# A change to a kernel

A Trainium2 kernel in Tile. Each change is traced through the code before it is run; then its result is given, and at the end why.

## The inputs

From the reference program:

~~~python
D_MODEL = 1024
BATCH = 1
SEQ = 256
DEPTH = 2
N_MIXERS = 2
N_HGRN_LAYERS = (DEPTH + 1) // 2
N_DSA_LAYERS = DEPTH // 2
HGRN_EXPAND = 128
HGRN_HEADS = D_MODEL // HGRN_EXPAND
HGRN_DK = HGRN_EXPAND
HGRN_DV = D_MODEL // HGRN_HEADS
HGRN_CHUNK = 32
ATT_HEADS = 16
ATT_HEAD_DIM = D_MODEL // ATT_HEADS
ATT_KV_HEADS = 2
ATT_GROUP = ATT_HEADS // ATT_KV_HEADS
IDX_HEADS = 8
IDX_HEAD_DIM = 64
TOPK_MAX = 256
Q_BLOCK = 128
DSA_SPLITS = (ATT_HEADS * ATT_HEAD_DIM, ATT_KV_HEADS * ATT_HEAD_DIM, ATT_KV_HEADS * ATT_HEAD_DIM,
              IDX_HEADS * IDX_HEAD_DIM, IDX_HEAD_DIM, IDX_HEADS)
DSA_IN_WIDTH = sum(DSA_SPLITS)
REL_BUCKETS = 32
REL_MAX_DIST = 128
D_FF = 2816
CONV_WIDTH = 3
EPS = 1e-6
NEG_BIG = -1e30
TINY = 1e-30
N_EVEN = (DEPTH + 1) // 2
N_ODD = DEPTH // 2
N_NORMS = 6
D_FF_2 = ((8 * D_MODEL // 3 + 127) // 128) * 128
FFN_RES = 0.5
SB_HEADS = 8
SB_HEAD_DIM = 64
SB_WIDTH = SB_HEADS * SB_HEAD_DIM
SB_BLOCK = 128
CONV_CH = D_MODEL // 2
def setup_inputs(seed=0):
    out = dict(first_inputs(seed))
    for name, value in second_inputs(seed + 1).items():
        if name != "x":
            out[name + "_2"] = value
    return out
def setup_inputs(seed=0):
    import zlib
    import numpy as np
    out = dict(_drawn_inputs(seed))
    spreads = {}
    factors = {'gla_b_gate_2': 8.0}
    for name, (base, spread) in spreads.items():
        noise = np.random.default_rng([zlib.crc32(name.encode()), seed]).standard_normal(out[name].shape)
        drawn = base * np.exp(spread * noise) if base else spread * noise
        out[name] = __import__('jax').numpy.asarray(drawn.astype(out[name].dtype))
    for name, factor in factors.items():
        out[name] = (out[name] * factor).astype(out[name].dtype)
    return out
~~~

## The kernel

This version passes the check below. Parts that the changes do not touch are left out, as marked.

~~~python
from contextlib import ExitStack
import numpy as np
import concourse.bass as bass
import concourse.tile as tile
from concourse import mybir
from concourse._compat import with_exitstack
F32 = mybir.dt.float32
F32R = mybir.dt.float32r
I32 = mybir.dt.int32
AF = mybir.ActivationFunctionType
OP = mybir.AluOpType
AX = mybir.AxisListType
PSUM = bass.MemoryType.PSUM
D = 1024
T = 256
# ... lines 16 to 26 left out
def _param_cols():
    off = 0
    for name, n in (
# ... lines 30 to 32 left out
        ("conv_dw_w_2", 124), ("conv_dw_b_2", 4), ("conv_ln_g_2", 4), ("conv_ln_b_2", 4),
# ... lines 34 to 39 left out
class Weights:
    def __init__(self, nc, ctx, tc, chunks, raw_bufs=3, bufs=4, ahead=3):
        self.nc = nc
        self.chunks = chunks
        self.raw_pool = ctx.enter_context(tc.tile_pool(name="wraw", bufs=raw_bufs))
        self.pool = ctx.enter_context(tc.tile_pool(name="wsplit", bufs=bufs))
        self.raw_bufs = raw_bufs
        self.ahead = ahead
        self.raw = {}
# ... lines 49 to 52 left out
        self.pool_cols = 0
# ... lines 54 to 58 left out
            t = self.raw_pool.tile([128, CW], F32, tag="raw", name=f"raw{c}")
# ... lines 60 to 62 left out
    def _queue(self):
# ... lines 64 to 67 left out
        while self.n_raw <= c:
            self._load()
        hi = self.pool.tile([128, CW], F32R, tag="whi", name=f"whi{c}")
        lo = self.pool.tile([128, CW], F32R, tag="wlo", name=f"wlo{c}")
        self.out[c] = (hi, lo)
        for i in range(2):
            self.pieces.append((c, i))
    def _low(self):
        if not self.open:
            return
        (c, i, pool_cols), self.open = self.open, None
        nc = self.nc
        hi, lo = self.out[c]
        raw = self.raw[c]
        n = self.chunks[c].shape[-1] // 2
        a = i * n
        if pool_cols and n > pool_cols:
            b = a + pool_cols
            nc.gpsimd.tensor_tensor(lo[:, a:b], raw[:, a:b], hi[:, a:b].bitcast(F32), OP.subtract)
            a = b
        b = (i + 1) * n
        nc.vector.tensor_tensor(lo[:, a:b], raw[:, a:b], hi[:, a:b].bitcast(F32), OP.subtract)
        if i == 1:
            self.raw.pop(c)
            self._load()
    def piece(self):
        if not self.pieces:
            return
        self._low()
        c, i = self.pieces.pop(0)
        n = self.chunks[c].shape[-1] // 2
        s = slice(i * n, (i + 1) * n)
        self.nc.scalar.activation(self.out[c][0][:, s], self.raw[c][:, s], AF.Copy)
        self.open = (c, i, self.pool_cols)
    def flush(self, low=False):
        while self.pieces:
            self.piece()
        if low:
            self._low()
    def catch_up(self):
        while self.pieces and self.pieces[0][0] <= self.pos + 1:
            self.piece()
        self._low()
    def start(self):
        for c in range(self.raw_bufs):
            t = self.raw[c] = self.raw_pool.tile([128, CW], F32, tag="raw", name=f"raw{c}")
            for s in (slice(0, CW // 2), slice(CW // 2, CW)) if c == 0 else (slice(0, CW),):
                self.nc.sync.dma_start(t[:, s], self.chunks[c][:, s])
                yield
        self.n_raw = self.raw_bufs
    def get(self):
        c = self.pos
        self.pos += 1
        while self.n_split <= c:
            self._queue()
        while self.pieces and self.pieces[0][0] <= c:
            self.piece()
        if self.open and self.open[0] <= c:
            self._low()
        self._queue()
        return self.out.pop(c)
@with_exitstack
def kernel_body(ctx: ExitStack, tc: tile.TileContext, a: dict, out: bass.AP, stop=None, dbg=None):
    nc = tc.nc
    ctx.enter_context(tc.manual_schedule())
    V, S, G, PE = nc.vector, nc.scalar, nc.gpsimd, nc.tensor
# ... lines 134 to 140 stand in the diff
        w = a[name]
        for i in idx:
            w = w[i]
        for c in range(w.shape[0]):
            chunks.append(w[c])
    add("hgrn_in"); add("hgrn_out")
    add("up", 0); add("down", 0)
    add("dsa_in"); add("dsa_v"); add("dsa_q"); add("dsa_out")
    add("up", 1); add("down", 1)
    for l in range(2):
        add("f1_in", l); add("f1_out", l)
        if l == 0:
            add("hyb_in"); add("hyb_out")
        else:
            add("gla_g"); add("gla_in"); add("gla_out")
        add("f2_in", l); add("f2_out", l)
    hT = st.tile([128, NK, T], F32, name="hT")
    xh = st.tile([128, NK, T], F32R, name="xh")
    xl = st.tile([128, NK, T], F32R, name="xl")
    par = cp.tile([128, NPAR], F32, name="par")
    W = Weights(nc, ctx, tc, chunks)
    start = W.start()
    nc.sync.dma_start(par[:, :8], a["par"][:, :8])
    next(start)
    for b in range(0, NK, 2):
        nc.sync.dma_start(hT[:, b:b + 2], a["x"][:, b:b + 2])
    next(start)
    next(start)
    nc.sync.dma_start(par[:, 8:], a["par"][:, 8:])
    ident = cp.tile([128, 128], F32, name="ident")
    nc.sync.dma_start(ident, a["ident"])
    for _ in start:
        pass
    W._queue()
    ones = cp.tile([128, 128], F32, name="ones")
    V.memset(ones, 1.0)
    def pcol(name, i=0, n=1):
        o = PARAMS[name][0] + i
        return par[:, o:o + n]
    g2 = cp.tile([128, 96], F32, name="g2")
    def post_gain(l, i):
        return g2[:, (l * 6 + i) * 8:(l * 6 + i + 1) * 8]
    class Stat:
        def __init__(self):
            self.n = 0
        def add(self, src, last=False, scale=1.0):
            if self.n == 0:
                self.acc = sm.tile([128, T], F32, tag="acc", name="acc", bufs=2)
                self.parts = [self.acc]
                S.activation(self.acc, src, AF.Square, scale=scale)
            else:
                sq = sm.tile([128, T], F32, tag="sq", name="sq", bufs=3)
                S.activation(sq, src, AF.Square, scale=scale)
                if last:
                    self.parts.append(sq)
                else:
                    G.tensor_tensor(self.acc, self.acc, sq, OP.add)
            self.n += 1
        def all(self, src, buf):
# ... lines 200 to 203 left out
            G.tensor_tensor(buf[:, 0:2], buf[:, 0:2], buf[:, 2:4], OP.add)
# ... lines 205 to 207 left out
        def sums(self):
            pss = [axp.tile([128, 512], F32, tag="ax", name="ps_st") for _ in range(2)]
# ... lines 210 to 228 left out
        if diag:
            dg = sm.tile([128, 2, 128], F32, tag="dg2", name="dg2", bufs=2)
            for i in range(w):
                c = slice(i, i + 1)
                V.tensor_scalar(t["u"][:, c], t["t"][:, c], t["r"][:, c], 1.5, OP.mult, OP.add)
            for i in range(w):
                c = slice(i, i + 1)
                V.tensor_scalar(dg[:, i], ident, t["u"][:, c], t["z"][:, c], OP.mult, OP.mult)
            V.tensor_tensor(t["y"], t["u"], t["z"], OP.mult)
            return t["y"], dg
        V.tensor_tensor(t["u"], t["t"], t["r"], OP.mult)
        V.scalar_tensor_tensor(t["y"], t["u"], 1.5, t["z"], OP.add, OP.mult)
        return t["y"]
    def spread(dg):
        ps = axp.tile([128, 512], F32, tag="ax", name="ps_sp")
        for tt in range(2):
            PE.matmul(ps[:, tt * 128:(tt + 1) * 128], ones, dg[:, tt], start=True, stop=True)
        return ps[:, :T]
    def spread_copy(ps):
        rb = sm.tile([128, T], F32, tag="rb", name="rb", bufs=2)
        S.activation(rb, ps, AF.Copy)
        return rb
    class Scale:
        def __init__(self, stat, begun=None, by_block=False):
            self.stat, self.begun, self.by_block = stat, begun, by_block
        def find(self):
            self.stat.finish()
            self.y = self.stat.y
        def found(self):
            self.rb = spread_copy(spread(self.stat.dg))
    class FinalScale:
        def __init__(self, stat, stat2, norm):
            self.stat, self.stat2, self.norm = stat, stat2, norm
            self.begun, self.by_block = None, False
        def find(self):
            self.stat.finish()
            r = self.stat.y
            t = sm.tile([128, 2], F32, tag="rr", name="rr", bufs=1)
            for i, ps in enumerate(self.stat2.sums()):
                V.tensor_scalar(t[:, i:i + 1], ps, r[:, i:i + 1], r[:, i:i + 1], OP.mult, OP.mult)
            y = rstd([t], 2, D)
            self.y = sm.tile([128, 2], F32, tag="ry", name="ry", bufs=1)
            V.tensor_tensor(self.y, y, r, OP.mult)
            self.dg = sm.tile([128, 2, 128], F32, tag="dg2", name="dg2", bufs=2)
            for i in range(2):
                V.tensor_scalar(self.dg[:, i], ident, self.y[:, i:i + 1], None, OP.mult)
        def found(self):
            self.rb = spread_copy(spread(self.dg))
            rp = spread(self.stat.dg)
            for i in range(NK):
                V.scalar_tensor_tensor(hT[:, i], hT[:, i], self.norm[:, i:i + 1], rp, OP.mult, OP.mult)
    def split_x(kb, gain):
        S.activation(xh[:, kb], hT[:, kb], AF.Copy, scale=gain[:, kb:kb + 1])
        V.scalar_tensor_tensor(xl[:, kb], hT[:, kb], gain[:, kb:kb + 1], xh[:, kb].bitcast(F32), OP.mult, OP.subtract)
# ... lines 283 to 290 stand in the diff
        def work(b, ps):
            g = evac(b, ps[:, 0]) if single else evac(b - 1, ps)
            if lag:
                next(g)
                for _ in range(2):
                    if b < nch * tiles // nk - 1:
                        W.piece()
                    step(behind)
                behind.append(g)
            else:
                for _ in g:
                    W.piece()
        c0 = 0
        if first or lead:
            slow = first and first.by_block
            c0 = min(nch, 2) if nk * 2 == tiles else 1
            nb = tiles * c0 // nk
            b0 = 0
            ws, pss = [], []
            if first and first.begun:
                w, t, joined = first.begun
                later.append([3, joined])
                ws, pss, b0 = [w], [t], 1
            while len(ws) < c0:
                ws.append(W.get())
            while 2 * len(pss) < nb:
                pss.append(mm_tile())
            early = first and not first.begun and not slow
            order = [(k, b, q) for q in ((0, 2), (1,)) for k in range(nk) for b in range(b0, nb)]
            if slow:
                order = [(k, b, (0, 2, 1)) for b in range(nb) for k in range(nk)]
            for k, b, q in order:
                if early and b == b0 and q == (1,) and k in (0, 6):
                    (first.found if k else first.find)()
                c, j = divmod(b * nk + k, tiles)
                for qq in q:
                    PE.matmul(pss[b // 2][:, b % 2], ws[c][qq == 2][:, j * 128:(j + 1) * 128], (ml if qq == 1 else mh)[:, k],
                              start=k == 0 and qq == 0 and (b % 2 == 0 or b == b0),
                              stop=k == nk - 1 and qq == 1 and (b % 2 == 1 or b == nb - 1))
            W.catch_up()
            if first:
                if not early:
                    later.extend(([1, first.find], [3, first.found]))
            for i, t in enumerate(pss):
                b = 2 * i + (not single)
                later.append([(1 if early else 3) + i, lambda b=b, t=t: work(b, t)])
        for c in range(c0, nch):
            hi, lo = W.get()
            if last:
                W.flush(low=True)
            for n, (j, q) in enumerate((j, q) for j in range(tiles) for q in (0, 1, 2)):
                b, k = divmod(c * tiles + j, nk)
                if k == 0 and q == 0 and (single or b % 2 == 0):
                    ps = mm_tile()
                PE.matmul(ps[:, 0 if single else b % 2], (lo if q == 2 else hi)[:, j * 128:(j + 1) * 128], (ml if q == 1 else mh)[:, k],
                          start=k == 0 and q == 0, stop=k == nk - 1 and q == 2)
                if n % 12 == 11:
                    tick()
                if k == nk - 1 and q == 2 and (single or b % 2 == 1):
                    work(b, ps)
                if n % 24 == 23:
# ... lines 352 to 359 stand in the diff
            hi, lo = W.get()
            kk, half = divmod(c, 2)
            if c == 2:
                drain(sides)
                evac, finish = after()
            if c == 2 or kk and gain is None:
                W.pool_cols = 512
                W.flush(low=True)
            for j in range(16):
                b, k = divmod(j, 4)
                b += half * 4
                o = pss[b // 2][:, b % 2]
                w = slice(j * 128, (j + 1) * 128)
                PE.matmul(o, hi[:, w], oh[kk][:, k], start=kk == 0 and k == 0 and b % 2 == 0, stop=False)
                PE.matmul(o, hi[:, w], ol[kk][:, k], start=False, stop=False)
                PE.matmul(o, lo[:, w], oh[kk][:, k], start=False, stop=kk == 1 and k == 3 and b % 2 == 1)
                if k == 3:
                    step(sides)
                    if not kk and gain is not None:
                        split_x(b, gain)
                    if kk and b % 2:
                        for _ in evac(b - 1, pss[b // 2]):
                            pass
            if c < 2:
                W.flush(low=c == 1)
        return finish()
    later = []
    def tick():
        for x in list(later):
            x[0] -= 1
            if x[0] <= 0:
                later.remove(x)
                x[1]()
    def run_a(nch, evac, sides=()):
        for c in range(nch):
            hi, lo = W.get()
            ps = mm_tile()
            for tt in range(2):
                o = ps[:, tt]
                for k in range(NK):
                    w = slice(k * 256, (k + 1) * 256)
                    x = slice(tt * 128, (tt + 1) * 128)
                    PE.matmul(o, xh[:, k, x], hi[:, w], start=k == 0, stop=False)
                    PE.matmul(o, xh[:, k, x], lo[:, w], start=False, stop=False)
                    PE.matmul(o, xl[:, k, x], hi[:, w], start=False, stop=k == NK - 1)
                    if k % 4 == 3:
                        tick()
                if tt == 1:
                    for _ in evac(c, ps):
                        W.piece()
                step(sides)
            W.flush()
    def step(sides):
        for s in list(sides):
            if next(s, "end") == "end":
                sides.remove(s)
    def drain(sides):
        while sides:
            step(sides)
    def staggered(gens):
        live = []
        gens = list(gens)
        while gens or live:
            if gens:
                live.append(gens.pop(0))
            for g in list(live):
                if next(g, "end") == "end":
                    live.remove(g)
            yield
    def alternate(gens):
        gens = list(gens)
        while gens:
            g = gens.pop(0)
            if next(g, "end") != "end":
                gens.append(g)
# ... lines 435 to 439 left out
    def after_plain(gain, pool):
        stat = Stat()
        def evac(b, ps):
# ... lines 443 to 446 left out
            for i, _ in bs:
                split_x(i, gain)
            for i, _ in bs:
# ... lines 450 to 452 left out
    def new_x(gain, buf, update, update_g, begun):
# ... lines 454 to 457 left out
        def lo(b):
            for i in (b, b + 1):
                V.scalar_tensor_tensor(xl[:, i], hT[:, i], gain[:, i:i + 1], xh[:, i].bitcast(F32), OP.mult, OP.subtract)
        def lo_g(b):
            hg = sm.tile([128, 2, T], F32, tag="hg2", name="hg", bufs=1)
            for i in (b, b + 1):
                S.activation(hg[:, i - b], hT[:, i], AF.Copy, scale=gain[:, i:i + 1])
            G.tensor_tensor(xl[:, b:b + 2], hg, xh[:, b:b + 2].bitcast(F32), OP.subtract)
        update_g(6)
        update(0)
        hi(0)
        update(2)
        hi(2)
        lo_g(2)
        update(4)
        hi(4)
        lo(0)
        hi(6)
        lo(4)
        lo(6)
        stat.all(hT, buf)
        return Scale(stat, begun)
    def after_norm(post, gain, pool, split=True):
        stat = Stat()
        fg = pool.tile([128, NK, T], F32, name="fg")
        if gain is not None:
            bh = pool.tile([128, NK, T], F32R, name="bh")
            bl = pool.tile([128, NK, T], F32R, name="bl")
            pg = sm.tile([128, NK], F32, tag="pg", name="pg", bufs=2)
            V.tensor_tensor(pg, post, gain, OP.mult)
        rest = []
        def parts(bs):
            if gain is not None:
                for i, p in bs:
                    V.scalar_tensor_tensor(bl[:, i], p, pg[:, i:i + 1], bh[:, i].bitcast(F32), OP.mult, OP.subtract)
            for i, p in bs:
                V.tensor_scalar(fg[:, i], p, post[:, i:i + 1], None, OP.mult)
        def evac(b, ps):
            if b == 0:
                warm_sqrt()
            bs = blocks(b, ps)
            for i, p in bs:
                stat.add(p, last=i == NK - 1)
            if gain is not None:
                for i, p in bs:
                    S.activation(bh[:, i], p, AF.Copy, scale=pg[:, i:i + 1])
            if bs[-1][0] < NK - 1:
                parts(bs)
            else:
                rest.append(lambda: parts(bs))
            yield
            if gain is not None and split:
                for i in ((0, 1), (2,), (3,), (4,), (5,), (6,), (7,), ())[b]:
                    split_x(i, gain)
        def finish():
            if gain is not None:
                w = W.get()
                psa = mm_tile()
                psb = axp.tile([128, 512], F32, tag="ax", name="ps_b")[:, :T]
                for o, mh, ml in ((psa[:, 0], xh, xl), (psb, bh, bl)):
                    for k in range(NK):
                        c = slice(k * 128, (k + 1) * 128)
                        PE.matmul(o, w[0][:, c], mh[:, k], start=k == 0, stop=False)
                        PE.matmul(o, w[1][:, c], mh[:, k], start=False, stop=False)
                        PE.matmul(o, w[0][:, c], ml[:, k], start=False, stop=k == NK - 1)
                        if o is not psb and k == 2:
                            stat.finish()
                            rest[0]()
                        if o is psb and k == 0:
                            rp = spread(stat.dg)
            else:
                rest[0]()
                stat.finish()
                rp = spread(stat.dg)
            V.tensor_tensor(fg[:, 0], fg[:, 0], rp, OP.mult)
            rb = spread_copy(rp)
            def update(b, e=V, r=rp, n=2):
                for c in range(b, b + 2, n):
                    s = slice(c, c + n)
                    if c or b:
                        e.tensor_tensor(fg[:, s], fg[:, s], bc(r, n), OP.mult)
                    e.tensor_tensor(hT[:, s], hT[:, s], fg[:, s], OP.add)
                    if gain is None:
                        nc.sync.dma_start(out[:, s], hT[:, s])
            if gain is None:
                update(6, G, rb)
                update(0, n=1)
                update(2)
                update(4)
                return
            def joined():
                t = sm.tile([128, T], F32, tag="hg", name="hg", bufs=1)
                V.tensor_tensor(t, psb, rb, OP.mult)
                V.tensor_tensor(psa[:, 0], psa[:, 0], t, OP.add)
            return new_x(gain, fg, lambda b: update(b, n=1 if b == 0 else 2), lambda b: update(b, G, rb), (w, psa, joined))
        return evac, finish
    def after_final(norm, gain, pool):
        stat, stat2 = Stat(), Stat()
        ng = sm.tile([128, NK], F32, tag="pg", name="pg", bufs=2)
        V.tensor_tensor(ng, norm, gain, OP.mult)
        def evac(b, ps):
            if b == 0:
                warm_sqrt()
            V.tensor_tensor(hT[:, b], ps, hT[:, b], OP.add)
            split_x(b, ng)
            stat.add(hT[:, b], last=b == NK - 1)
            stat2.add(hT[:, b], last=b == NK - 1, scale=norm[:, b:b + 1])
            yield
        return evac, lambda: FinalScale(stat, stat2, norm)
    def ffn(r, after, conv=None):
        with tc.tile_pool(name="ffn", bufs=1, reuse_waits="tile") as fp, ExitStack() as up:
            ft = up.enter_context(tc.tile_pool(name="fft", bufs=2, reuse_waits="tile"))
            hh = fp.tile([128, NF, T], F32R, name="hh")
            hl = fp.tile([128, NF, T], F32R, name="hl")
            if conv is not None:
                us = [ft.tile([128, 2, T + 2], F32, name=f"u{i}", bufs=1) for i in range(3)]
                for u in us:
                    G.memset(u[:, :, 0:2], 0.0)
            def evac_conv(b, ps):
                j = b // 2
                u = us[j % 3]
                def w(i, k):
                    return pcol("ffn_conv_w", (conv * 3 + k) * 2 * NF + i * NF + j)
                V.tensor_tensor(u[:, :, 2:], ps, bc(r.rb, 2), OP.mult)
                for i in range(2):
                    S.activation(ps[:, i], u[:, i, 2:], AF.Identity, bias=pcol("ffn_conv_b", conv * 2 * NF + i * NF + j), scale=w(i, 2))
# ... lines 584 to 592 left out
                G.tensor_tensor(s, s, y[:, 1], OP.mult)
                split2(hh[:, j], hl[:, j], s, G)
            def evac_glu(b, ps):
# ... lines 596 to 601 left out
                G.tensor_tensor(s, s, u[:, 1], OP.mult)
                yield
                split2(hh[:, j], hl[:, j], s, G)
            W.pool_cols = 0
            run_b(22, NK, xh, xl, evac_glu if conv is None else evac_conv, first=r, lag=conv is not None)
            up.close()
            W.pool_cols = 0
# ... lines 609 to 611 left out
    def decay_levels(Ft, QE, KE, nh, lmask, AT, ready):
        while not ready():
# ... lines 614 to 625 left out
        for li, m in enumerate(LEVELS):
# ... lines 627 to 638 left out
            G.tensor_tensor(k4[:, :, 0], k4[:, :, 0], fo.to_broadcast([128, nh * nb, m]), OP.mult)
            V.tensor_tensor(q4[:, :, 1], q4[:, :, 1], fe.to_broadcast([128, nh * nb, m]), OP.mult)
            if m < 64:
                G.tensor_tensor(fo, fo, fe, OP.mult)
# ... lines 643 to 653 left out
    def decay_out(pool, heads, dv, I, gain, Gt, oh, ol, gated):
# ... lines 655 to 660 left out
        for i, (h, at) in enumerate(heads):
# ... lines 662 to 682 left out
        while not gated():
# ... lines 684 to 702 left out
    def hgrn(r, after):
        W.pool_cols = POOL['hgrn']
        with ExitStack() as ctx2:
            p = ctx2.enter_context(tc.tile_pool(name="hg", bufs=1, reuse_waits="tile"))
# ... lines 707 to 711 left out
            s = pcol("hgrn_lower_bounds", 0, 8)
# ... lines 713 to 718 left out
            I = p.tile([128, 2, D], F32, name="I")
# ... lines 720 to 722 left out
            lv = [ctx2.enter_context(ExitStack()) for _ in range(2)]
            for i in (1, 0):
                lp = lv[i].enter_context(tc.tile_pool(name=f"hgl{i}", bufs=1, reuse_waits="tile"))
# ... lines 726 to 738 left out
            def evac_q(b, ps):
                V.tensor_tensor(Q[b // 4][:, b % 4:b % 4 + 2], ps, bc(r.rb, 2), OP.mult)
                done.append(b)
                yield
            def evac_g(b, ps):
# ... lines 744 to 747 left out
                done.append(b + 10)
            done = []
            oh, ol = [None] * 2, [None] * 2
            def half(i):
                yield from decay_levels(Ft[i], Q[i], K[i], 4, lmask, AT[i], lambda: 4 * i + 2 in done)
                if i == 0:
                    lv[0].close()
                    pool.append(ctx2.enter_context(tc.tile_pool(name="hgo", bufs=1, reuse_waits="tile")))
                while not pool or 8 not in done:
# ... lines 757 to 761 left out
                for u in (0, 2):
                    hs = [(4 * i + h, AT[i][:, h]) for h in (u, u + 1)]
                    us.append(decay_out(po, hs, 128, I, pcol("hgrn_gate_norm"), Gt, oh[i][:, u:u + 2], ol[i][:, u:u + 2],
                                        lambda b=4 * i + u: b + 10 in done))
                yield from staggered(us)
                done.append(20 + i)
# ... lines 768 to 774 left out
            done.append(8)
            run_b(4, NK, xh, xl, evac_g, sides=sides)
            while 20 not in done:
                step(sides)
            return run_o(oh, ol, lambda: after(pool[0]), sides)
    def dsa(r, after):
        W.pool_cols = POOL['dsa']
        with tc.tile_pool(name="ds", bufs=1, reuse_waits="tile") as p, \
                tc.tile_pool(name="dsd", bufs=1, space=bass.MemoryType.DRAM) as dp:
# ... lines 784 to 794 left out
            cq = ch.enter_context(tc.tile_pool(name="dsc", bufs=1, reuse_waits="tile"))
# ... lines 796 to 819 left out
            def evac_q(b, ps):
                V.tensor_tensor(qT[:, b:b + 2], ps, bc(r.rb, 2), OP.mult)
                ready.append(b // 2)
                yield
            def choose():
                sc = p.tile([128, 384], F32, name="sc")
                for tt, h0, nh in ((0, 0, 8), (1, 0, 4), (1, 4, 4)):
                    n = (tt + 1) * 128
                    dst = sc[:, tt * 128:tt * 128 + n]
                    pss = [axp.tile([128, 512], F32, tag="ax", name="ps_ix") for _ in range(2)]
# ... lines 830 to 854 left out
                for u in range(8):
                    for lo, n in ((0, 128), (128, 256)):
                        d = bm[:, 2 * u:2 * u + 2, lo:lo + n]
                        G.tensor_tensor(d, d, bc(sc[:, lo:lo + n][:, ::-1], 2), OP.add)
                yield
            def heads(p):
                st = {}
                def logits(u):
                    pss = [axp.tile([128, 512], F32, tag="ax", name="ps_lg") for _ in range(2)]
# ... lines 864 to 901 left out
                def values(u):
# ... lines 903 to 911 left out
                    done.append(u)
                for n in range(11):
                    while n < 8 and n // 2 not in ready:
                        yield
                    for f, d in ((logits, 0), (turn, 2), (exps, 1), (turned, 2), (biased, 0), (values, 3)):
                        if 0 <= n - d < 8:
                            f(n - d)
                    yield
            def core():
                yield from choose()
                ch.close()
                with tc.tile_pool(name="dsh", bufs=1, reuse_waits="tile") as hp:
                    yield from heads(hp)
            ready = []
            done = []
            run_b(1, NK, xh, xl, evac_kw, first=r)
            run_b(2, NK, xh, xl, evac_scaled(qi, r))
            ps = axp.tile([128, 512], F32, tag="ax", name="ps_rb")
            PE.matmul(ps[0:32, :], rel, onehot, start=True, stop=True)
            bv = cq.tile([128, 512], F32, tag="rl", name="bv", bufs=2)[0:32]
            S.activation(bv, ps[0:32, :], AF.Copy)
            bd = dp.tile([32, 512], F32, name="bd")
            nc.scalar.dma_start(bd, bv)
            for lo, n in ((0, 128), (128, 256)):
                src = bass.AP(tensor=bd.tensor, offset=bd.offset, ap=[[1, 128], [512, 16], [1, n]])
                nc.scalar.dma_start(bm[:, :, lo:lo + n], src)
            sides = [core()]
            run_b(1, NK, xh, xl, evac_v, single=True, tiles=8, sides=sides)
            run_b(4, NK, xh, xl, evac_q, sides=sides)
            while 3 not in done:
                step(sides)
            return run_o(oh, ol, lambda: after(p), sides)
    def hyb(r, after, gain):
        W.pool_cols = POOL['hyb']
        with ExitStack() as ctx2:
            po = ctx2.enter_context(tc.tile_pool(name="hyo", bufs=1, reuse_waits="tile"))
            oh = [po.tile([128, 4, T], F32R, name=f"oh{i}") for i in range(2)]
            ol = [po.tile([128, 4, T], F32R, name=f"ol{i}") for i in range(2)]
            parts = ctx2.enter_context(ExitStack())
            p = parts.enter_context(tc.tile_pool(name="hy", bufs=1, reuse_waits="tile"))
            tri = p.tile([128, 128], F32, name="tri")
            nc.scalar.dma_start(tri, a["tri"])
            sbm = p.tile([128, 384], F32, name="sbm")
            nc.scalar.dma_start(sbm, a["sb_mask"])
            PAD = 30
            c = p.tile([128, 4, T + PAD], F32, name="c")
            G.memset(c[:, :, 0:PAD], 0.0)
            qT = p.tile([128, 4, T], F32, name="qT")
            kT = p.tile([128, 4, T], F32, name="kT")
            vt = p.tile([128, 2, 512], F32, name="vt")
            cv = p.tile([128, 4, T], F32, name="cv")
            cg = p.tile([128, 4, T], F32, name="cg")
            def evac_u(b, ps):
                t = p.tile([128, 2, T], F32, tag="ut", name="ut", bufs=2)
                V.tensor_tensor(t, ps, bc(r.rb, 2), OP.mult)
                yield
# ... lines 968 to 982 stand in the diff
                    if k == 0:
                        S.activation(cg[:, j], x, AF.Copy, scale=w)
                    else:
                        t = p.tile([128, T], F32, tag="tp", name="tp", bufs=4)
                        S.activation(t, x, AF.Copy, scale=w)
                        G.tensor_tensor(cg[:, j], cg[:, j], t, OP.add)
                for jj in (0, 2):
                    while jj + 1 not in conv_ready:
# ... lines 991 to 996 stand in the diff
                            tap_v(*dv.pop(0))
                        for _ in range(-(-len(gv) // n)):
# ... lines 999 to 1006 stand in the diff
                V.tensor_tensor(s, s, cv[:, 3], OP.add)
                while 3 not in done:
                    yield
                ps = axp.tile([128, 512], F32, tag="ax", name="ps_mu")
                PE.matmul(ps[:, :T], ones, s, start=True, stop=True)
                stat = Stat()
                for j in range(4):
                    V.scalar_tensor_tensor(cv[:, j], ps[:, :T], -1.0 / 512, cv[:, j], OP.mult, OP.add)
                    stat.add(cv[:, j], last=j == 3)
                yield
                stat.finish(512)
                yield
                rc = spread_copy(spread(stat.dg))
                V.tensor_tensor(cv, cv, bc(rc, 4), OP.mult)
                for j in range(4):
                    S.activation(cv[:, j], cv[:, j], AF.Silu, bias=pcol("conv_ln_b_2", j), scale=pcol("conv_ln_g_2", j))
                split2(oh[1], ol[1], cv)
                yield
            def heads():
                z, e, q, o = {}, {}, {}, {}
                def scores(h):
                    c = slice(h % 2 * 64, h % 2 * 64 + 64)
                    q[h] = ps = axp.tile([128, 512], F32, tag="ax", name="ps_z")
                    PE.matmul(ps[:, 0:256], kT[c, h // 2, 0:128], qT[c, h // 2], start=True, stop=True)
                    PE.matmul(ps[:, 256:384], kT[c, h // 2, 128:256], qT[c, h // 2, 128:256], start=True, stop=True)
                def masked(h):
                    z[h] = p.tile([128, 384], F32, tag="z", name="z", bufs=5)
                    e[h] = p.tile([128, 384], F32, tag="e", name="e", bufs=3)
                    V.scalar_tensor_tensor(z[h], q.pop(h)[:, :384], 0.125, sbm, OP.mult, OP.add)
                def log1p(h):
                    S.activation(e[h], z[h], AF.Abs)
                    S.activation(e[h], e[h], AF.Exp, scale=-1.0)
                    S.activation(e[h], e[h], AF.Ln, bias=1.0)
                def softplus(h):
                    V.scalar_tensor_tensor(e[h], z[h], 0.0, e[h], OP.max, OP.add)
                def suffix(h):
                    L = e.pop(h)
                    q[h] = ps = axp.tile([128, 512], F32, tag="ax", name="ps_sf")
                    PE.matmul(ps[:, 0:256], tri, L[:, 0:256], start=True, stop=False)
                    PE.matmul(ps[:, 128:256], ones, L[:, 256:384], start=False, stop=True)
                    PE.matmul(ps[:, 256:384], tri, L[:, 256:384], start=True, stop=True)
                def rest(h):
                    V.tensor_tensor(z[h], z[h], q.pop(h)[:, :384], OP.subtract)
                def exp(h):
                    S.activation(z[h], z[h], AF.Exp)
                def values(h):
                    if h % 2 == 0:
                        o[0] = axp.tile([128, 512], F32, tag="ax", name="ps_sv")
                    w = z.pop(h)
                    ps = o[0][h % 2 * 64:h % 2 * 64 + 64, 0:256]
                    d = slice(h * 64, (h + 1) * 64)
                    PE.matmul(ps, vt[:, 0, d], w[:, 0:256], start=True, stop=False)
                    PE.matmul(ps[:, 128:256], vt[:, 1, d], w[:, 256:384], start=False, stop=True)
                def split(h):
                    if h % 2:
                        split2(oh[0][:, h // 2], ol[0][:, h // 2], o[0][:, :T])
                        done.append(h // 2)
                for n in range(12):
                    while n < 8 and n // 2 not in ready:
                        yield
                    if n == 0:
                        S.preload_act_table_set("natural_log_exp_and_others")
                    for f, d in ((values, 4), (suffix, 2), (scores, 0), (log1p, 1), (exp, 3),
                                 (rest, 2), (masked, 0), (softplus, 1), (split, 4)):
                        if 0 <= n - d < 8:
                            f(n - d)
                    yield
            def evac_kq(b, ps):
                dst, c = (kT, qT)[b // 2 % 2], b // 4 * 2
                V.tensor_tensor(dst[:, c:c + 2], ps, bc(r.rb, 2), OP.mult)
                if dst is qT:
                    ready.extend((c, c + 1))
                yield
            ready, done, conv_ready = [], [], []
            sides = [dw()]
            run_b(4, NK, xh, xl, evac_u, first=r, sides=sides)
            run_a(2, evac_tok(vt, r), sides)
            sides.insert(0, heads())
            W.pool_cols = 256
            run_b(4, NK, xh, xl, evac_kq, sides=sides)
            while 3 not in done:
                step(sides)
            def behind():
                parts.close()
                return after(ctx2.enter_context(tc.tile_pool(name="hyf", bufs=1, reuse_waits="tile")), split=False)
            return run_o(oh, ol, behind, sides, gain)
    def gla(r, after, gain):
        W.pool_cols = POOL['gla']
        with ExitStack() as ctx2:
            po = ctx2.enter_context(tc.tile_pool(name="glp", bufs=1, reuse_waits="tile"))
            oh = [po.tile([128, 4, T], F32R, name=f"oh{i}") for i in range(2)]
            ol = [po.tile([128, 4, T], F32R, name=f"ol{i}") for i in range(2)]
            parts = ctx2.enter_context(ExitStack())
            p = parts.enter_context(tc.tile_pool(name="gl", bufs=1, reuse_waits="tile"))
            lmask = p.tile([128, 7 * 128], I32, name="lmask")
            nc.scalar.dma_start(lmask, a["lmask"])
            I = p.tile([128, 2, D], F32, name="I")
            Gt = p.tile([128, 8, T], F32, name="Gt")
            AT = [p.tile([128, 2, 384], F32, name=f"AT{i}") for i in range(2)]
            Ft = [p.tile([128, 2, T], F32, name=f"Ft{i}") for i in range(2)]
            Q = [p.tile([128, 2, T], F32, name=f"Q{i}") for i in range(2)]
            K = [p.tile([128, 2, T], F32, name=f"K{i}") for i in range(2)]
            gp = parts.enter_context(ExitStack())
            lp = gp.enter_context(tc.tile_pool(name="gll", bufs=1, reuse_waits="tile"))
            wg = lp.tile([32, 512], F32, name="wg")
            nc.scalar.dma_start(wg, a["gla_wg"])
            glr = lp.tile([128, T], F32, name="glr")
            def evac_g(b, ps):
                V.tensor_tensor(glr, ps, r.rb, OP.mult)
                done.append(40)
                yield
            def gates():
                while 40 not in done:
                    yield
                pss = [axp.tile([128, 512], F32, tag="ax", name="ps_g") for _ in range(2)]
                for j in range(4):
                    PE.matmul(pss[j // 2][:, j % 2 * T:(j % 2 + 1) * T], wg[:, j * 128:(j + 1) * 128], glr[0:32], start=True, stop=True)
                S.preload_act_table_set("natural_log_exp_and_others")
                z = [lp.tile([128, 2 * T], F32, name=f"gz{i}") for i in range(2)]
                e = [lp.tile([128, 2 * T], F32, name=f"ge{i}") for i in range(2)]
                for j in range(4):
                    c = slice(j % 2 * T, (j % 2 + 1) * T)
                    S.activation(z[j // 2][:, c], pss[j // 2][:, c], AF.Identity, bias=pcol("gla_b_gate_2", j))
                yield
                for i in range(2):
                    V.scalar_tensor_tensor(e[i], z[i], -1.0, z[i], OP.mult, OP.min)
                for i in range(2):
                    S.activation(e[i], e[i], AF.Exp)
                    S.activation(e[i], e[i], AF.Ln, bias=1.0)
                yield
                for i in range(2):
                    V.scalar_tensor_tensor(z[i], z[i], 0.0, e[i], OP.min, OP.subtract)
                    S.activation(Ft[i].rearrange("p a b -> p (a b)"), z[i], AF.Exp, scale=1.0 / 16)
                yield
                done.append(41)
                gp.close()
                pool.append(parts.enter_context(tc.tile_pool(name="glo", bufs=1, reuse_waits="tile")))
            def evac_qk(b, ps):
# ... lines 1145 to 1147 left out
                else:
                    V.scalar_tensor_tensor(Q[i], ps, float(128 ** -0.5), bc(r.rb, 2), OP.mult, OP.mult)
                    done.append(i)
                yield
            def evac_r(b, ps):
# ... lines 1153 to 1156 left out
                done.append(b + 10)
            done = []
            pool = []
            def half(i):
                yield from decay_levels(Ft[i], Q[i], K[i], 2, lmask, AT[i], lambda: i in done and 41 in done)
                while 8 not in done:
                    yield
                us = []
                for u in range(2):
                    h = 2 * i + u
                    us.append(decay_out(pool[0], [(h, AT[i][:, u])], 256, I, pcol("gla_norm_g_2", 0, 2), Gt,
                                        oh[i][:, 2 * u:2 * u + 2], ol[i][:, 2 * u:2 * u + 2], lambda h=h: 2 * h + 10 in done))
                yield from staggered(us)
                done.append(20 + i)
# ... lines 1171 to 1174 left out
            done.append(8)
            run_b(4, NK, xh, xl, evac_r, sides=sides)
            while 20 not in done:
                step(sides)
            def behind():
                parts.close()
                return after(ctx2.enter_context(tc.tile_pool(name="glf", bufs=1, reuse_waits="tile")), split=False)
            return run_o(oh, ol, behind, sides, gain)
    gain = pcol("attn_norm", 0, 8)
    W.piece()
    W._low()
    for b in range(NK):
        split_x(b, gain)
    W.flush(low=True)
    W._queue()
    W.flush(low=True)
# ... lines 1191 to 1193 left out
    W._queue()
    W.flush(low=True)
    V.tensor_copy(g2, pcol("norm_g_2", 0, 96))
# ... lines 1197 to 1200 left out
    ng = [[pcol("norm_g_2", (l * 6 + i) * 8, 8) for i in range(6)] for l in range(2)]
# ... lines 1202 to 1207 left out
    phases = [
        lambda r: hgrn(r, plain(pcol("ffn_norm", 0, 8))),
        lambda r: ffn(r, plain(pcol("attn_norm", 8, 8)), conv=0),
        lambda r: dsa(r, plain(pcol("ffn_norm", 8, 8))),
        lambda r: ffn(r, final(pcol("final_norm", 0, 8), ng[0][0]), conv=1),
# ... lines 1213 to 1315 left out
~~~

## The check

Each version is built for the chip and then run in the instruction-level simulator with its race detector on. The run must end, and the outputs must be finite and agree with the reference within bounds. A version can fail by a data race, a semaphore race, a deadlock, NaN or inf, wrong values, a read of memory that it has not written, or a refusal by the build. The simulator fills memory that was never written with NaN and refuses most reads of bytes that still belong to an earlier tile. Tile gives a tile its slot at its first write; tiles of one tag take their slots in the order in which the code first writes them, while other ready work may be reordered; a deadlock over slots is found when the kernel is built. The race detector takes semaphore waits and drains, with what follows from them, as order. Queue order serves between TensorE's matmuls and transposes, except in the row-tile case below; on another engine it does not order a compute instruction's write after an earlier compute instruction's read, whatever the distance. It also counts as data races, when nothing orders them, two engines on one PSUM bank and 32-partition quadrant, reads included; two matmuls from different row tiles of one tiling mode into one bank and quadrant; and two Pool instructions in which different Q7 cores both read or both write the same 16 partitions, the cores being counted from each operand's start partition. A wait on an engine's compute instruction covers its earlier compute instructions. Most reads of SBUF or PSUM bytes last written under another tensor's name are refused, padding included.

## Change 1, to the kernel above

~~~diff
--- before.py
+++ after.py
@@ -134,7 +134,7 @@
     cp = ctx.enter_context(tc.tile_pool(name="const", bufs=1))
     st = ctx.enter_context(tc.tile_pool(name="state", bufs=1))
     sm = ctx.enter_context(tc.tile_pool(name="small", bufs=3))
-    mmp = ctx.enter_context(tc.tile_pool(name="mm", bufs=4, space=PSUM))
+    mmp = [ctx.enter_context(tc.tile_pool(name=f"mm{i}", bufs=2, space=PSUM)) for i in range(2)]
     axp = ctx.enter_context(tc.tile_pool(name="ax", bufs=4, space=PSUM))
     chunks = []
     def add(name, *idx):
@@ -283,8 +283,11 @@
     def split2(hi, lo, src, eng=None):
         S.activation(hi, src, AF.Copy)
         (eng or V).tensor_tensor(lo, src, hi.bitcast(F32), OP.subtract)
+    lent = [0, 1]
     def mm_tile():
-        return mmp.tile([128, 2, T], F32, tag="mm", name="mm")
+        i = lent.pop(0)
+        lent.append(i)
+        return mmp[i].tile([128, 2, T], F32, tag="mm", name="mm")
     def run_b(nch, nk, mh, ml, evac, sides=(), single=False, first=None, tiles=16, last=False, lead=False, lag=False):
         ps = None
         behind = []
@@ -352,8 +355,9 @@
                     step(sides)
             if not lag or c < nch - 1:
                 W.flush()
-        drain(behind)
-        W.flush()
+        if lag:
+            drain(behind)
+            W.flush()
     def run_o(oh, ol, after, sides=(), gain=None):
         pss = [mm_tile() for _ in range(4)]
         for c in range(4):
@@ -968,15 +972,16 @@
                 S.activation(t[:, 1], t[:, 1], AF.Sigmoid)
                 G.tensor_tensor(c[:, b // 2, PAD:], t[:, 0], t[:, 1], OP.mult)
                 conv_ready.append(b // 2)
-            NP, SN = (13, 13, 13, 13), (11, 11, 11, 11)
+            NP, SN = (12, 12, 12, 12), (11, 11, 11, 11)
             def dw():
+                pv = []
                 def tap_v(j, k):
                     w = pcol("conv_dw_w_2", k * 4 + j)
                     x = c[:, j, k:k + T]
                     if k == NP[j]:
-                        V.tensor_scalar(cv[:, j], x, w, pcol("conv_dw_b_2", j), OP.mult, OP.add)
+                        V.tensor_scalar(pv[j // 2][:, j % 2], x, w, pcol("conv_dw_b_2", j), OP.mult, OP.add)
                     else:
-                        V.scalar_tensor_tensor(cv[:, j], x, w, cv[:, j], OP.mult, OP.add)
+                        V.scalar_tensor_tensor(pv[j // 2][:, j % 2], x, w, pv[j // 2][:, j % 2], OP.mult, OP.add)
                 def tap_g(j, k):
                     w = pcol("conv_dw_w_2", k * 4 + j)
                     x = c[:, j, k:k + T]
@@ -991,6 +996,9 @@
                         yield
                     dv = [(j, k) for k in range(NP[jj], 31) for j in (jj, jj + 1)]
                     gv = [(j, k) for k in range(NP[jj]) for j in (jj, jj + 1)]
+                    if not pv:
+                        lent.remove(1)
+                    pv.append(mmp[1].tile([128, 2, T], F32, tag="mm", name="cv"))
                     n = SN[jj]
                     while dv or gv:
                         for _ in range(-(-len(dv) // n)):
@@ -999,8 +1007,8 @@
                             tap_g(*gv.pop(0))
                         n -= 1
                         yield
-                for j in range(4):
-                    G.tensor_tensor(cv[:, j], cv[:, j], cg[:, j], OP.add)
+                    V.tensor_tensor(cv[:, jj:jj + 2], pv[jj // 2], cg[:, jj:jj + 2], OP.add)
+                lent.append(1)
                 s = p.tile([128, T], F32, name="cs")
                 V.tensor_tensor(s, cv[:, 0], cv[:, 1], OP.add)
                 V.tensor_tensor(s, s, cv[:, 2], OP.add)
~~~

### Trace

1. The diff, hunk by hunk.
 - Pools: one PSUM pool "mm" with 4 slots of [128, 2, 256] F32 (2 KiB, one bank each) becomes mm0 and mm1, 2 slots each. "ax" keeps 4.
 - `mm_tile` rotates a list `lent = [0, 1]`, popping the head and appending it again.
 - `run_b` end: `drain(behind)` and `W.flush()` run only under `lag`.
 - `NP` goes from 13 to 12. The V taps accumulate in `pv[j // 2][:, j % 2]` in PSUM instead of SBUF `cv[:, j]`.
 - Before the first pair `lent.remove(1)`; each pair takes one mm1 tile.
 - After each pair V adds `pv` and `cg` into `cv`; after both pairs `lent.append(1)`. The G loop of four adds goes.

2. Space. 2 + 2 + 4 = 8 banks of 2 KiB, exactly the 16 KiB per partition that the Trainium skill's PSUM page gives. It fits.

3. Is the tail of `run_b` needed when `lag` is false? `behind` is filled only in the `if lag` branch, so that drain was empty. `if not lag or c < nch - 1: W.flush()` flushes after every chunk of the main loop. Where c0 equals nch, the flush could differ, but `get()` finishes any piece with index `<= c` and calls `_low()`. No unsplit chunk is handed out.

4. Are the new operands legal? `V.scalar_tensor_tensor(pv, x, w, pv)` reads one PSUM tensor and one SBUF tensor, with a pointer scalar, and writes F32. The PSUM page allows one tensor input from PSUM and 4-byte writes. The closing add reads `pv` (PSUM) and `cg` (SBUF). No Pool instruction touches `pv`. Legal.

5. Who writes `pv` first? For each j, `dv` starts at k = NP[j] = 12, and that tap is `V.tensor_scalar` with the bias, a plain overwrite. Half 0 and half 1 of the tile are both written at k = 12 before any read. `gv` covers k = 0 to 11; its k = 0 tap writes `cg`. Together 19 + 12 = 31 taps. `cv` is now first written by the joining add, and every read of it stands after that. Nothing unwritten is read.

6. Do pv tiles collide with matmuls in one bank? Each tile holds its own bank and two live tiles never share one. While 1 is out of `lent`, matmul tiles come from mm0 only. `run_a` and the `run_b` main loop keep one tile at a time, so two slots suffice there.

7. `run_o` is different: `pss = [mm_tile() for _ in range(4)]` keeps four tiles live, as c = 0 and 1 write `pss[0..3]` and c = 2 and 3 accumulate onto them again. It needs two tiles from each pool. Question: has `lent.append(1)` run by then? Steps of `dw` must be counted.

8. Steps that `dw` needs. `n` starts at 11. `dv` holds 38 taps and goes 4,4,4,4,4,3,3,3,3,3,3: exactly 11 trips, each ending in `yield`. The second pair takes 11 more. Trip 1 is productive step 1, trip 11 step 11, trip 12 (after the first add) step 12, trip 22 step 22. `lent.append(1)` needs step 23.

9. When is productive step 1? In `run_b(4, NK, xh, xl, evac_u, first=r, sides=sides)`, nk * 2 = 16 = tiles, so c0 = 2, nb = 4 and `pss` has two tiles. The opening part has no `step`. `hyb` stands after "f1_out", whose post-norm path is `after_norm` with a gain. Its `finish` takes the next chunk by `W.get()` and `new_x` returns `Scale(stat, begun)`. The phase lines for `hyb` are left out, but only this path fits the macaron order. With `first.begun` set, `early` is false and the two works get counts 3 and 4.

10. Chunk c = 2 ticks at n = 11, 23, 35, 47. Work for b = 1 runs at n = 35 (conv_ready 0), and that for b = 3 at n = 47 (conv_ready 1). At the step of n = 23 `dw` still waits for 1. At n = 47 the tick comes first, then `work(5)`, then `step(sides)`: productive step 1. `lent` becomes [0]. Chunk 3 steps twice: steps 2 and 3.

11. `run_a(2, ...)` has `step(sides)` inside the tt loop: 4 steps, total 7. `conv_ready` holds 3 by then, so the second pair never waits.

12. `run_b(4, ..., evac_kq)` has no `first`, so c0 = 0: 4 chunks of 2 steps, total 15. `heads` needs `ready` 0, which comes with `work(3)` in chunk 1. So it runs n = 0 at that run's step 4, n = 1 and 2 in chunk 2, n = 3 at step 7, and n = 4 at step 8, since `ready` 2 arrives just before.

13. `while 3 not in done: step(sides)`. `split(7)` runs at n = 11 (d = 4) and appends 3. From n = 5 to 11 are 7 steps, total 15 + 7 = 22. `heads` was inserted at index 0; in step 22 it ends its work, then `dw` runs trip 22 and yields. The loop exits. The add of the second pair and `lent.append(1)` have not run. `lent` is [0].

14. Does anything in `run_o` step `dw` before the tiles are taken? `pss` is its first line, and `drain(sides)` comes at c == 2. So all four tiles are mm0 tiles, with 2 slots.
 - c = 0, b = 0 to 3: `pss[0]` and `pss[1]` take both slots.
 - c = 1, b = 4: the first matmul into `pss[2]` needs a slot.
 - `pss[0]` is released only after `evac` reads it at c = 2 or 3, after later matmuls write it. Under `manual_schedule` those stand behind the waiting matmul on the in-order TensorE queue.
 The wait is circular. The later `lent.append(1)` does not change tiles already bound to mm0.

15. Could one extra step save it? Only if the opening works had counts 1 and 2, the `early` case, would `dw` start at n = 23 and reach step 23 in time. Step 9 shows `begun` set, so `early` is false. A `by_block` scale would give 3 and 4 too.

16. Forecast: operands, first writes and banks hold. What remains is the slot cycle in hyb's `run_o`, fixed by code order and independent of timing, and found at build. The residual doubt is the left-out phase line that hands `hyb` its scale.

Verdict before the run: it deadlocks (chance of passing: 10 in 100).

### Result

The version deadlocked.

~~~text
DeadlockException: Deadlock detected!
Tile mm_11035 (needed by I-11163, InstMatmult from kernel.py::377) is waiting for a slot of tag 'mm' (without tag= or offset=, a tile's tag is its name) of pool 'mm0' (bufs=2); all of that tag's slots are held by mm_11033, mm_11034.
Tile whi146_11231 (needed by I-11242, InstActivation from kernel.py::100) is waiting for a slot of tag 'whi' of pool 'wsplit' (bufs=4); all of that tag's slots are held by whi142_10655, whi143_10764, whi144_11037, whi145_11161.
Tile raw149_11248 (needed by I-11249, InstDMACopy from kernel.py::60) is waiting for a slot of tag 'raw' of pool 'wraw' (bufs=3); all of that tag's slots are held by raw146_11155, raw147_11221, raw148_11229.
If the tiles on a line above must be live at the same time, raise bufs= for their tag or give some of them another tag.
  line 1319, in kernel: with _tile.TileContext(nc) as tc:
~~~

## Trying a fix

Steps 13 and 14 found this: mm_11033 and mm_11034 are pss[0] and pss[1], mm_11035 is pss[2]; the whi and raw lines likely follow from the stalled queue. The loop before run_o must also step until lent holds both pools, so pss alternates.

~~~diff
--- before.py
+++ after.py
@@ -1093,5 +1093,5 @@
             W.pool_cols = 256
             run_b(4, NK, xh, xl, evac_kq, sides=sides)
-            while 3 not in done:
+            while 3 not in done or len(lent) < 2:
                 step(sides)
             def behind():
~~~

One more pass is due: heads ends, dw emits the second joining add, appends 1 and, as 3 is in done, goes on to its next yield. The four pss tiles then split two and two, and both pv tiles have had their last use. No space is added. The mean matmul merely moves ahead of run_o. The residual risk is a race or a wrong value that the refused build hid. Chance of passing: 88 in 100.

The patched version passed the check.

The pass confirms that stepping `dw` before `run_o` until `lent` holds both pools closes the slot cycle, and that the refused build hid no second fault this check can see; the patched version was not run on a chip. It cures the fault. By the count one resume is missing, and all of it, with the joining add, the centring and the squares and not the mean matmul alone, now stands ahead of `run_o` in program order. A trip fewer for the second pair, through `SN[2]`, might also serve; no run tested it.

## Why change 1 failed

A tile keeps its slot until its last use, so tiles that must be live together need that many slots in the pools they were bound to at `mm_tile()`. The message names the slots and their holders; the binding is read from `lent`, which was still `[0]`, so all four tiles were bound to the two slots of `mm0`. Before the change one four-slot pool served all four tiles, whatever `dw` had done. Moving `NP` by a tap or two would not help: `SN` sets the trips.

On a chip. The build stops while the instructions are being ordered, so no program exists and nothing reaches a chip.

The trace in hindsight. The forecast was right, and steps 13 and 14 decided it. One detail in step 14 is imprecise: "at c = 2 or 3". `pss[0]` holds blocks 0 and 1, which both finish at c = 2. Step 9 rested on left-out phase lines for `begun`, and step 15 showed that an `early` start would have given the missing resume. The failing run rules that start out: three tiles of `run_o` in `mm0` mean that pool 1 was still out.

To carry over. When a generator takes a tile pool out of rotation, check that the pool is back before the next code binds more live tiles than the remaining pools have slots. A count of its resumes or a wait for the return shows this; another generator's flag alone does not.
